# A change to a kernel

A Trainium2 kernel in Tile. Each change is traced through the code before it is run; then its result is given, and at the end why.

## The inputs

From the reference program:

~~~python
D_MODEL = 1024
BATCH = 1
SEQ = 512
DEPTH = 1
CHUNK = 64
QBLK = 128
N_MIXERS = 4
N_MEM = 256
ATT_HEADS = 16
ATT_HD = D_MODEL // ATT_HEADS
ML_HEADS = 4
ML_DK = D_MODEL // 2 // ML_HEADS
ML_DV = D_MODEL // ML_HEADS
GLA_HEADS = 4
GLA_DK = D_MODEL // 2 // GLA_HEADS
GLA_DV = D_MODEL // GLA_HEADS
GLA_RANK = 16
GLA_TAU = 16.0
XA_HEADS = 4
XA_HD = D_MODEL // XA_HEADS
D_FF = 2816
CONV_W = 3
DN_ALPHA = (2.0 * DEPTH) ** 0.25
DN_BETA = (8.0 * DEPTH) ** -0.25
LN_EPS = 1e-5
RMS_EPS = 1e-6
FOX_F_BIAS = 2.0
ML_F_BIAS = 3.0
SB_IN = 3 * D_MODEL
FOX_IN = 3 * D_MODEL + ATT_HEADS
ML_WIDTHS = [ML_HEADS * ML_DK, ML_HEADS * ML_DK, ML_HEADS * ML_DV, ML_HEADS * ML_DV, ML_HEADS, ML_HEADS]
GLA_WIDTHS = [GLA_HEADS * GLA_DK, GLA_HEADS * GLA_DK, GLA_HEADS * GLA_DV, GLA_HEADS * GLA_DV, GLA_RANK]
F32 = jnp.float32
HEAD_A = 64
N_HEADS_A = 8
C_A = N_HEADS_A * HEAD_A
R_DECAY = 64
R_ICLR = 64
R_VRES = 32
GN_EPS = HEAD_A * 1e-5
C_B = 512
C_C = 512
N_POOL_GROUPS = 4
def setup_inputs(seed=0):
    out = dict(first_inputs(seed))
    for name, value in second_inputs(seed + 1).items():
        if name != "x":
            out[name + "_2"] = value
    return out
def setup_inputs(seed=0):
    import zlib
    import numpy as np
    out = dict(_drawn_inputs(seed))
    spreads = {}
    factors = {'ffn_conv_b': 4.148,
     'rwkv_w_up_2': 28.766,
     'rwkv_a0_2': 4.333,
     'rwkv_k_k_2': 13.595,
     'rwkv_gn_b_2': 7.606,
     'rwkv_k_a_2': 2.693}
    for name, (base, spread) in spreads.items():
        noise = np.random.default_rng([zlib.crc32(name.encode()), seed]).standard_normal(out[name].shape)
        drawn = base * np.exp(spread * noise) if base else spread * noise
        out[name] = __import__('jax').numpy.asarray(drawn.astype(out[name].dtype))
    for name, factor in factors.items():
        out[name] = (out[name] * factor).astype(out[name].dtype)
    return out
~~~

## The kernel

This version passes the check below. Parts that the changes do not touch are left out, as marked.

~~~python
import math
from contextlib import ExitStack
import concourse.bass as bass
import concourse.tile as tile
from concourse import mybir
from concourse._compat import with_exitstack
from concourse.masks import make_identity
F32 = mybir.dt.float32
F32R = mybir.dt.float32r
I32 = mybir.dt.int32
AF = mybir.ActivationFunctionType
ALU = mybir.AluOpType
PSUM = bass.MemoryType.PSUM
P = 128
S = 512
D = 1024
KC = D // P
NT = S // P
M = 256
HD = 64
NPAIR = 8
FF = 2816
NF = FF // P
ALPHA = 2.0 ** 0.25
LN_EPS = 1e-5
RMS_EPS = 1e-6
MAGIC = 0x5F3759DF
COLS = {}
# ... lines 29 to 35 left out
GN_EPS = 64e-5
def f32(ap):
    return ap.bitcast(F32)
class Split:
    def __init__(self, hi, lo):
        self.hi, self.lo = hi, lo
@with_exitstack
def model_kernel(ctx: ExitStack, tc: tile.TileContext, a: dict, out: bass.AP, dbg: dict):
    nc = tc.nc
    stop = dbg.get("stop")
    V, G, A, T = nc.vector, nc.gpsimd, nc.scalar, nc.tensor
    ctx.enter_context(tc.manual_schedule())
    const = ctx.enter_context(tc.tile_pool(name="const", bufs=1))
    wp = ctx.enter_context(tc.tile_pool(name="wp", bufs=1))
    big = ctx.enter_context(tc.tile_pool(name="big", bufs=1))
    sm = ctx.enter_context(tc.tile_pool(name="sm", bufs=1))
    psp = ctx.enter_context(tc.tile_pool(name="psp", bufs=1, space=PSUM))
    ALLS = slice(None)
    tok = lambda t: slice(t * P, (t + 1) * P)
# ... lines 55 to 57 left out
    def bank(tag, name, shape=None):
        return psp.tile(shape or [P, S], F32, tag=tag, bufs={"g": 3, "a": 2, "b": 2, "c": 1}[tag], name=name)
    def bigt(name, shape, dt=F32R):
        return big.tile(shape, dt, tag="B", bufs=5, name=name)
    def big_split(name, shape):
        return Split(bigt(name + "h", shape), bigt(name + "l", shape))
    def sub(s, *idx):
        return Split(s.hi[idx], s.lo[idx])
    units = []
# ... lines 67 to 69 left out
    RAW, CONV = 2, 4
    ahead, lo_ring = [3], [V]
    def w_load():
        i = loaded[0]
        if i >= len(units) or i >= conved[0] + RAW:
            return False
        raws[i] = wp.tile([P, 1024], F32, tag="wr", bufs=RAW, name="wr")
        nc.sync.dma_start(raws[i], units[i])
        loaded[0] += 1
        return True
    def w_conv():
# ... lines 81 to 90 left out
        else:
            w = Split(wp.tile([P, 1024], F32R, tag="wh", bufs=CONV, name="wh"),
                      wp.tile([P, 1024], F32R, tag="wl", bufs=CONV, name="wl"))
# ... lines 94 to 101 left out
    def w_take():
        i = taken[0]
        taken[0] += 1
        while i not in ready:
            w_load()
            if not w_conv():
                assert i in ready, "no room for the weights"
        return ready.pop(i)
    def w_done(n=1):
        freed[0] += n
    def pump():
        w_load()
        if conved[0] < taken[0] + ahead[0]:
            w_conv()
        w_load()
    def view(w, k, n):
        return Split(w.hi.rearrange("p (k n) -> p k n", k=k, n=n), w.lo.rearrange("p (k n) -> p k n", k=k, n=n))
    back = []
    clock = [0]
    QUANT = dbg.get("quant", 1700)
    def tick():
        pump()
        for b in list(back):
            if b[1] > 0:
                b[1] -= 1
                continue
            try:
                b[1] = (next(b[0]) or 1) - 1
            except StopIteration:
                back.remove(b)
    def drain():
        while back:
            tick()
    def until(done):
        while not done():
            tick()
    def beside(gen, wait=0):
        back.append([gen, wait])
    def mm(ps, l, r, start, stop):
        T.matmul(ps, l, r, start=start, stop=stop)
        clock[0] += max(r.shape[-1], 256) / 2.4
        if clock[0] >= QUANT:
            clock[0] = 0
            return True
        return False
    def mm3(ps, pairs, start=True, stop=True, ticks=True):
        n = len(pairs)
        for z in range(3):
            for j, (l, r) in enumerate(pairs):
                due = mm(ps, (l.hi, l.hi, l.lo)[z], (r.hi, r.lo, r.hi)[z], start=start and z == 0 and j == 0,
                         stop=stop and z == 2 and j == n - 1)
                if due and ticks:
                    tick()
    def split_from(ps, hi, lo):
        A.copy(hi, ps)
        V.tensor_tensor(lo, ps, f32(hi), ALU.subtract)
    def split_to(x, hi, lo):
        A.copy(hi, x)
        G.tensor_tensor(lo, x, f32(hi), ALU.subtract)
        return Split(hi, lo)
    def gemm_T(ps, w, x, t0=0, t1=S):
        wv = view(w, KC, P)
        mm3(ps, [(sub(wv, ALLS, k), sub(x, ALLS, k, slice(t0, t1))) for k in range(KC)])
    def chunk(x, n=S, tag="g"):
        ps = bank(tag, "ps_chunk")
        gemm_T(ps[:, 0:n], w_take(), x, 0, n)
        w_done()
        return ps
    def chunks_by_halves(tags, x, between):
        pss = [bank(t, "ps_lead") for t in tags]
        ws = [w_take() for _ in tags]
        for h in range(2):
            for c, (ps, w) in enumerate(zip(pss, ws)):
                gemm_T(ps[:, h * 256:(h + 1) * 256], w, x, h * 256, (h + 1) * 256)
                if h == 0:
                    between(c)
                else:
                    w_done()
        return pss
    def rsqrt(v, eps):
        n = v.shape[1]
        new = lambda name: sm.tile([P, n], F32, tag=f"rs{n}", bufs=12, name=name)
        ve, nv, y, t = new("rs_v"), new("rs_n"), new("rs_y"), new("rs_t")
        V.tensor_scalar(ve, v, eps, None, ALU.add)
        V.tensor_scalar(nv, v, eps, -0.5, ALU.add, ALU.mult)
        V.tensor_scalar(y.bitcast(I32), ve.bitcast(I32), -0.5, float(MAGIC), ALU.mult, ALU.add)
        for _ in range(3):
            if n == 1:
                V.scalar_tensor_tensor(t, y, nv, y, ALU.mult, ALU.mult)
            else:
                V.tensor_tensor(t, y, y, ALU.mult)
                V.tensor_tensor(t, t, nv, ALU.mult)
            V.scalar_tensor_tensor(y, t, 1.5, y, ALU.add, ALU.mult)
        return y
    def col(name, j=0, n=1):
        o = COLS[name] + j
        return colp[:, o:o + n]
    def row_param(make, src, name):
        t = make(name, [P, D])
        nc.sync.dma_start(t, src.partition_broadcast(P))
        return t
    parts = [(0, 14), (14, 22)]
    def rows_units(name, *steps):
        for n, cs in steps:
            for c in cs:
                if n:
                    spare_units.add(len(units))
                units.append(a[name][n, c])
    for hp in range(NPAIR):
        qk = [a["w_qk"][hp], a["w_qk"][NPAIR + hp]]
        v = lambda g: [a["w_v"][g, 0], a["w_v"][g, 1]]
        units += qk + v(0) if hp == 0 else qk + v((hp + 1) // 2) if hp % 2 and hp < 7 else qk
    units += [a["w_xk"][c] for c in range(8)]
# ... lines 215 to 217 left out
    rows_units("w_xo", (0, range(3)), (1, range(3)), (0, [3]), (1, [3]))
    for f0, f1 in parts:
        units += [a["w_ff"][j] for c in range(f0, f1) for j in (c, NF + c)]
        if f1 == NF:
            rows_units("w_dn", *[(n, range(f0 // 2, f1 // 2)) for n in range(2)])
        else:
            units += [a["w_dn"][n, c] for n in range(2) for c in range(f0 // 2, f1 // 2)]
    units += [a["w_in"][16]]
    units += [a["w_in"][4 * n + p] for p in (0, 1) for n in range(3)]
    units += [a["w_in"][c + i] for i in range(4) for c in (21, 25, 17, 29)]
    merge_units = lambda n: [u for d in range(0, 8, 2)
                             for u in (a["w_in"][41 + 8 * n + d], a["w_br"][n, d // 2], a["w_in"][42 + 8 * n + d])]
    units += merge_units(1)
# ... lines 231 to 240 left out
    at = at_ctx.enter_context(tc.tile_pool(name="at", bufs=1))
    def att(tag, bufs, name, shape=None, dt=F32):
        return at.tile(shape or [P, S], dt, tag=tag, bufs=bufs, name=name)
    def load_x(k):
        x_raw[k] = att("w", 5, "xr")
        nc.scalar.dma_start(x_raw[k], a["xT"][k])
    def conv_x(k):
        xr = x_raw.pop(k)
        A.copy(xT.hi[:, k], xr)
        V.tensor_tensor(xT.lo[:, k], xr, f32(xT.hi[:, k]), ALU.subtract)
    om = const.tile([P, 17], F32, name="om")
    oka = const.tile([P, 4], F32, name="oka")
    bd1 = const.tile([P, 2, HD], F32, name="bd1")
    tri = const.tile([P, 2, 32], F32, name="tri")
    wup = const.tile([P, 512], F32, name="wup")
    def small_constants():
        V.tensor_scalar(om, col("mu", 0, 17), -1.0, 1.0, ALU.mult, ALU.add)
        V.tensor_scalar(oka, col("k_a", 0, 4), -1.0, 1.0, ALU.mult, ALU.add)
        nc.sync.dma_start(wup[0:64], a["w_up"])
        nc.sync.dma_start(wup[64:128], a["a_up"])
# ... lines 261 to 282 left out
    colp = const.tile([P, a["cols"].shape[1]], F32, name="colp")
    nc.sync.dma_start(colp, a["cols"])
    ident = const.tile([P, P], F32, name="ident")
    make_identity(nc, ident)
    masks = at.tile([P, 3, S], F32, name="masks")
# ... lines 288 to 291 left out
    def gemm_qk():
        ps = chunk(xT)
        r = Split(att("qk", 8, "qkh", dt=F32R), att("qk", 8, "qkl", dt=F32R))
        split_from(ps, r.hi, r.lo)
        return r
    vws = []
    def gemm_v(vs, t):
        if not vws:
            vws.extend(view(w_take(), 4, 256) for _ in range(2))
        ps = bank("g", "ps_v", [P, 2, 2, HD])
        mm3(ps.rearrange("p a b d -> p (a b d)"),
            [(sub(xT, ALLS, k, tok(t)), sub(vws[k // 4], ALLS, k % 4)) for k in range(KC)])
        if t == NT - 1:
            vws.clear()
# ... lines 306 to 310 left out
    def attention(hp, q, k, vs):
        w, wT = {}, {}
        def scores(ps, e, i, o):
            n = (i + 1) * P
            mm3(ps[:, o:o + n], [(sub(q, hrow(e), tok(i)), sub(k, hrow(e), slice(0, n)))], ticks=False)
        def weights_of(pss, m):
            keep = att("keep", 2, "keep")
            n = S // len(pss)
            for j, ps in enumerate(pss):
                A.activation(keep[:, j * n:(j + 1) * n], ps[:, 0:n], AF.Sigmoid, scale=-0.125)
            r = att("r", 2, "r")
            V.tensor_tensor_scan(r[:, ::-1], keep[:, ::-1], masks[:, m, ::-1], 1.0, ALU.mult, ALU.max)
            t = att("w", 5, "w")
            G.tensor_tensor(t[:, 0:S - 1], r[:, 1:S], r[:, 0:S - 1], ALU.subtract)
            zero = {0: t[:, 127:512:384], 1: t[:, 511:512], 2: t[:, 255:512:256]}[m]
            G.memset(zero, 0.0)
            return t
        def group(parts):
            ps = bank("b", "ps_t", [P, 4, P])
            s = Split(att("wth", 5, "wth", dt=F32R), att("wtl", 5, "wtl", dt=F32R))
            for n, (e, i, j) in enumerate(parts):
                src, o = w[e, i]
                T.transpose(ps[:, n], src[:, o + j * P:o + (j + 1) * P], ident)
                wT.setdefault((e, j), (s, n))
            split_from(ps.rearrange("p a b -> p (a b)"), s.hi, s.lo)
        pss = [bank("a", "ps_s") for _ in range(2)]
        for e in range(2):
            scores(pss[e], e, 1, 0)
        t = weights_of(pss, 2)
        w[0, 1], w[1, 1] = (t, 0), (t, 256)
        yield
# ... lines 342 to 352 left out
        def values(e):
            ps = bank("c", "ps_o")
            for j in range(4):
                s, n = wT[e, j]
                wid = (4 - j) * P
                lhs = vs[j][:, hp % 2, 2 * e:2 * e + 2, :].rearrange("p a d -> p (a d)")
                for z, part in enumerate((s.hi, s.lo)):
                    T.matmul(ps[:, j * P:S], lhs, part[:, n * P:n * P + wid],
                             start=(j == 0 and z == 0), stop=(j == 3 and z == 1))
            own, oth = hrow(e), hrow(1 - e)
            A.copy(tmp[own], ps[oth])
            V.tensor_tensor(y[own], ps[own], tmp[own], ALU.add)
        group([(0, i, 0) for i in range(4)])
        group([(0, 1, 1), (0, 2, 1), (0, 3, 1), (0, 3, 3)])
# ... lines 367 to 377 left out
    def load_mem():
        raws = []
        for i in range(4):
            raws.append(att("v", 8, "mr", [P, 2, M]))
            nc.sync.dma_start(raws[i], a["memT"][2 * i:2 * i + 2].rearrange("k p m -> p k m"))
        yield 4
        for i, r in enumerate(raws):
            d = (ALLS, slice(2 * i, 2 * i + 2))
            A.copy(memT.hi[d], r)
            V.tensor_tensor(memT.lo[d], r, f32(memT.hi[d]), ALU.subtract)
            yield
    vs = {0: [], 1: [], 2: [], 3: []}
    for hp in range(NPAIR):
        if hp == 7:
            memT = bigt("memT", [P, 2, KC, M])
            memT = Split(memT[:, 0], memT[:, 1])
            beside(load_mem())
        if hp and hp % 2 == 0:
            for t in (2, 3):
# ... lines 397 to 402 left out
        elif hp % 2 and hp < 7:
            for t in (0, 1):
                gemm_v(vs[(hp + 1) // 2], t)
        drain()
        beside(attention(hp, q, k, vs[hp // 2]))
    small_constants()
    kT = bigt("kT", [P, 2, KC, M])
    kT = Split(kT[:, 0], kT[:, 1])
    hres = bigt("hres", [P, NT, D], F32)
    for t in range(NT):
        nc.sync.dma_start(hres[:, t], a["x"][t])
    for c in range(KC):
        ps = chunk(memT, M)
        split_from(ps[:, 0:M], kT.hi[:, c], kT.lo[:, c])
    drain()
    def dump(tiles):
        for k, t in enumerate(tiles):
            nc.sync.dma_start(out[k], t)
    if stop == "y1":
        for k in range(NPAIR):
            t = att("keep", 2, "dbg")
            V.tensor_tensor(t, f32(yT.hi[:, k]), f32(yT.lo[:, k]), ALU.add)
            nc.sync.dma_start(out[k], t)
        at_ctx.close()
# ... lines 427 to 429 left out
    def half(t, n):
        return hres[:, t, n * 512:(n + 1) * 512]
    def row_stats(t, n):
        if n == 0:
            stats[t] = sm.tile([P, 2, 6], F32, tag="bn", bufs=4, name="bn")
        V.bn_stats(stats[t][:, n], half(t, n))
    def add_residual(ps, t, n, scale=ALPHA):
        if scale is None:
            V.tensor_tensor(half(t, n), half(t, n), ps, ALU.add)
        else:
            V.scalar_tensor_tensor(half(t, n), half(t, n), scale, ps, ALU.mult, ALU.add)
    def moments(t):
        mv = sm.tile([P, 2], F32, tag="mv", bufs=4, name="mv")
        V.bn_aggr(mv, stats[t])
        return mv
    def layer_norm(pool, t, g, b):
        mv = moments(t)
        rs = rsqrt(mv[:, 1:2], LN_EPS)
        tmp = pool.tile([P, D], F32, tag="lnt", bufs=1, name="lnt")
        V.scalar_tensor_tensor(tmp, hres[:, t], mv[:, 0:1], g, ALU.subtract, ALU.mult)
        V.scalar_tensor_tensor(hres[:, t], tmp, rs, b, ALU.mult, ALU.add)
    def to_T(src, hT, t, c, diag=None):
        ps = bank("b", "ps_hT", [P, 4, P])
        for k in range(4):
            s = src[:, (4 * c + k) * P:(4 * c + k + 1) * P]
            if diag is None:
                T.transpose(ps[:, k], s, ident)
            else:
                T.matmul(ps[:, k], s, diag, start=True, stop=True)
        d = (ALLS, slice(4 * c, 4 * c + 4), tok(t))
        split_from(ps, hT.hi[d], hT.lo[d])
    PLAN = [((0, 1), 0, 0, 8), ((0,), 1, 0, 8), ((1,), 1, 0, 8)] + [((t,), n, 0, 8) for t in (2, 3) for n in range(2)]
    def gemm_rows(x, finish, room, plan=PLAN):
        spare.extend(room)
        ahead[0] = 4
        ws = {}
        pss = {}
        for step in plan:
            if callable(step):
                step()
                continue
            ts, n, k0, k1 = step
            for k in range(k0, k1):
                if (n, k // 2) not in ws:
                    ws[n, k // 2] = view(w_take(), 2, 512)
                for t in ts:
                    if k == 0:
                        pss[t, n] = bank("g", "ps_rows")
                    mm3(pss[t, n], [(sub(x(k), ALLS, tok(t)), sub(ws[n, k // 2], ALLS, k % 2))], start=k == 0, stop=k == 7)
                if k % 2 and n == 0 and ts[-1] == 3:
                    w_done()
            if len(ws) == 8:
                lo_ring[0] = G
            if k1 == 8:
                for t in ts:
                    finish(t, n, pss.pop((t, n)))
        ahead[0], lo_ring[0] = 3, V
    def spare_in(h, l):
        h, l = (x.rearrange("p a b -> p (a b)").rearrange("p (u n) -> p u n", n=1024) for x in (h, l))
        return [Split(h[:, i], l[:, i]) for i in range(4)]
    turned = set()
    def turn(src, hT, t, diag=None):
        for c in range(2):
            to_T(src, hT(), t, c, diag)
            if c == 0:
                yield
        turned.add(t)
    xa_ctx = ExitStack()
    xa = xa_ctx.enter_context(tc.tile_pool(name="xa", bufs=1))
    def four(name, shape, dt=F32):
        return xa.tile(shape, dt, tag="four", bufs=2, name=name)
    ln_g, ln_b = row_param(four, a["ln_g"][0], "ln_g"), row_param(four, a["ln_b"][0], "ln_b")
    xa_big = lambda name: xa.tile([P, KC, S], F32R, tag="hT", bufs=2, name=name)
    hT = Split(xa_big("h1Th"), xa_big("h1Tl"))
    def finish_norm(pool, gb, hT):
        def finish(t, n, ps):
            add_residual(ps, t, n)
            row_stats(t, n)
            if n == 1:
                layer_norm(pool, t, *gb)
                beside(turn(hres[:, t], hT, t), 4)
        return finish
    def eight(name, shape):
        return xa.tile(shape, F32R, tag="eight", bufs=2, name=name)
    gemm_rows(lambda k: sub(yT, ALLS, k), finish_norm(xa, (ln_g, ln_b), lambda: hT),
              spare_in(eight("wxh", [P, 8, 512]), eight("wxl", [P, 8, 512])))
    vm = eight("vm", [P, 2, 2, D])
    vm = Split(vm[:, 0], vm[:, 1])
    for n in range(2):
        ws = [view(w_take(), 2, 512) for _ in range(4)]
        pss = [bank(t, "ps_v2") for t in ("gg", "gc")[n]]
        for k in range(KC):
            for m in range(2):
                mm3(pss[m], [(sub(memT, ALLS, k, tok(m)), sub(ws[k // 2], ALLS, k % 2))], start=k == 0, stop=k == KC - 1)
            if k % 2:
                w_done()
        for m in range(2):
            d = (ALLS, m, slice(n * 512, (n + 1) * 512))
            split_from(pss[m], vm.hi[d], vm.lo[d])
    if stop == "h1":
        dump([hres[:, t] for t in range(NT)])
# ... lines 531 to 534 left out
    def memory_head(h):
        pT = Split(four("pTh", [P, 2, S], F32R), four("pTl", [P, 2, S], F32R))
        prs = []
        for t0 in (0, 2):
            ps = bank("a", "ps_z", [P, 2, M])
            for u in range(2):
                mm3(ps[:, u], [(sub(qT, ALLS, 2 * h + c, tok(t0 + u)), sub(kT, ALLS, 2 * h + c)) for c in range(2)],
                    ticks=False)
            mx, nm, sums, ri = (sm.tile([P, 2], F32, tag=n, bufs=4, name=n) for n in ("mx", "nm", "sums", "ri"))
            V.reduce_max(mx, ps, mybir.AxisListType.X)
            V.tensor_scalar(nm, mx, -1.0 / 16, None, ALU.mult)
            e = xa.tile([P, 2, M], F32, tag="e", bufs=2, name="e")
# ... lines 547 to 553 left out
        for t0, pr in zip((0, 2), prs):
            ps = bank("b", "ps_pT", [P, 2, 2, P])
            for u in range(2):
                for m in range(2):
                    T.transpose(ps[:, m, u], pr[:, u, m * P:(m + 1) * P], ident)
            d = (ALLS, ALLS, slice(t0 * P, (t0 + 2) * P))
            split_from(ps.rearrange("p m u t -> p m (u t)"), pT.hi[d], pT.lo[d])
            yield
        for c in range(2):
            ps = bank("ca"[c], "ps_o2")
            o = h * 256 + c * P
            mm3(ps, [(sub(vm, ALLS, m, slice(o, o + P)), sub(pT, ALLS, m)) for m in range(2)], ticks=False)
            split_from(ps, oT[2 * h + c].hi, oT[2 * h + c].lo)
    for i, t in enumerate((bigt("oT0", [P, 4, 2, S]), eight("oT1", [P, 4, 2, S]))):
        for c in range(4):
            oT[4 * i + c] = Split(t[:, c, 0], t[:, c, 1])
    def in_turn(gens, n):
        for i in range(n):
            while len(gens) == i:
                yield
            yield from gens[i]
            yield
    heads = []
    until(lambda: len(turned) == NT)
    turned.clear()
    for c in range(KC):
        ps = chunk(hT)
        split_from(ps, qT.hi[:, c], qT.lo[:, c])
        if c % 2:
            heads.append(memory_head(c // 2))
            if c == 1:
                beside(in_turn(heads, 4))
    gb = []
    def after_heads():
        drain()
        gb.extend(row_param(four, a[n][1], n) for n in ("ln_g", "ln_b"))
    room = spare_in(xa_big("wxh"), xa_big("wxl"))
    h2 = {}
    def h2T():
        if not h2:
            h2["t"] = big_split("h2T", [P, KC, S])
        return h2["t"]
    gemm_rows(lambda k: oT[k], finish_norm(xa, gb, h2T), room,
              [((0, 1), 0, 0, 6), ((0,), 1, 0, 6), after_heads, ((0, 1), 0, 6, 8), ((0,), 1, 6, 8)] + PLAN[2:])
    hT = h2T()
    if stop == "h2":
        dump([hres[:, t] for t in range(NT)])
        xa_ctx.close()
        return
    xa_ctx.close()
    ff_ctx = ExitStack()
    ff = ff_ctx.enter_context(tc.tile_pool(name="ff", bufs=1))
    ff_row = lambda n, s: ff.tile(s, F32, name=n)
    ln_g, ln_b = (row_param(ff_row, a[n][2], n) for n in ("ln_g", "ln_b"))
    pre = row_param(ff_row, a["pre_w"][0], "pre")
    dram = ctx.enter_context(tc.tile_pool(name="dram", bufs=1, space=bass.MemoryType.DRAM))
    x2 = dram.tile([NT, P, D], F32, name="x2")
    h3 = {}
    def h3T():
        if not h3:
            h3["t"] = big_split("h3T", [P, KC, S])
        return h3["t"]
    gv = {}
    gv_big = {}
    def conv(j, ps):
        cw = lambda r: col(f"ffw{r}", j)
        c = ff.tile([P, S], F32, tag="c", bufs=3, name="c")
        A.activation(c, ps, AF.Identity, scale=cw(2), bias=col("ffb", j))
        for r in (1, 0):
            V.scalar_tensor_tensor(c[:, 2 - r:S], ps[:, 0:S - 2 + r], cw(r), c[:, 2 - r:S], ALU.mult, ALU.add)
        return c
    def gated(f, cg, cv):
        A.activation(cg, cg, AF.Gelu_apprx_tanh)
        G.tensor_tensor(cv, cg, cv, ALU.mult)
        if f < 8:
            if f % 4 == 0:
                gv_big[f // 4] = bigt("gvb", [P, 4, 2, S])
            g = gv_big[f // 4][:, f % 4]
        else:
            g = ff.tile([P, 2, S], F32R, tag="gv", bufs=8, name="gv")
        gv[f] = split_to(cv, g[:, 0], g[:, 1])
    def halves_ready(c):
        if c == 3:
            until(lambda: len(turned) == NT)
    until(lambda: {0, 1} <= turned)
    lead = chunks_by_halves("ggga", hT, halves_ready)
    turned.clear()
    for pi, (f0, f1) in enumerate(parts):
        for f in range(f0, f1):
            cs = []
            for isv in range(2):
                ps = lead.pop(0) if lead else chunk(hT)
                cs.append(conv(f + NF * isv, ps))
            gated(f, *cs)
        last = pi == 1
        def finish_down(t, n, ps):
            add_residual(ps, t, n, None if last else ALPHA)
            if last:
                row_stats(t, n)
                if n == 1:
                    layer_norm(ff, t, ln_g, ln_b)
                    if stop != "x2":
                        beside(second_in(t, *second_norm(t)), 4)
        def second_norm(t):
            nc.sync.dma_start(x2[t], hres[:, t])
            sq = ff.tile([P, D], F32, tag="sq", bufs=1, name="sq")
            ms = sm.tile([P, 1], F32, tag="ms", bufs=4, name="ms")
            A.activation(sq, hres[:, t], AF.Square, accum_out=ms)
            hp = ff.tile([P, D], F32, tag="hp", bufs=2, name="hp")
            G.tensor_tensor(hp, hres[:, t], pre, ALU.mult)
            return ms, hp
        def second_in(t, ms, hp):
            ms2 = sm.tile([P, 1], F32, tag="ms2", bufs=4, name="ms2")
            V.tensor_scalar(ms2, ms, 1.0 / D, None, ALU.mult)
            nx = rsqrt(ms2, RMS_EPS)
            diag = ff.tile([P, P], F32, tag="diag", bufs=2, name="diag")
            V.tensor_scalar(diag, ident, nx, None, ALU.mult)
            yield 2
            yield from turn(hp, h3T, t, diag)
        if last:
            gemm_rows(lambda k: gv[f0 + k], finish_down, spare_in(bigt("wxh", [P, 8, 512]), bigt("wxl", [P, 8, 512])))
        else:
            for n in range(2):
                pss = [bank(t, "ps_d") for t in ("aabb" if n == 0 else "gggc")]
                for f in range(f0, f1):
                    if (f - f0) % 2 == 0:
                        w = view(w_take(), 2, 512)
                    for t in range(NT):
                        mm3(pss[t], [(sub(gv[f], ALLS, tok(t)), sub(w, ALLS, (f - f0) % 2))], start=f == f0, stop=f == f1 - 1)
                    if (f - f0) % 2:
                        w_done()
                for t in range(NT):
                    finish_down(t, n, pss[t])
    if stop == "x2":
        dump([hres[:, t] for t in range(NT)])
        ff_ctx.close()
        return
    until(lambda: {0, 1} <= turned)
    hT = h3T()
    lead = chunks_by_halves("ggga", hT, halves_ready)
    drain()
    ff_ctx.close()
    b2 = ctx.enter_context(tc.tile_pool(name="b2", bufs=1))
    def slot(name, shape=None, dt=F32):
        return b2.tile(shape or [P, S], dt, tag="p", bufs=26, name=name)
    def temp(name, shape=None, dt=F32):
        return b2.tile(shape or [P, S], dt, tag="e", bufs=4, name=name)
    def quad(name, shape, dt=F32):
        return b2.tile(shape, dt, tag="q4", bufs=3, name=name)
    reset = b2.tile([P, 16, 32], F32, name="reset")
    G.memset(reset, 1.0)
    G.memset(reset[:, :, 0:1], 0.0)
    def proj_in():
        return lead.pop(0) if lead else chunk(hT)
    def shifted(j, name, make):
        ps = proj_in()
        s = make(name)
        A.activation(s, ps, AF.Identity, scale=om[:, j:j + 1])
        V.scalar_tensor_tensor(s[:, 1:S], ps[:, 0:S - 1], col("mu", j), s[:, 1:S], ALU.mult, ALU.add)
        return s
    def silu(x, name, ps=False):
        sg = temp(name + "_s")
        A.activation(sg, x, AF.Sigmoid)
        (V if ps else G).tensor_tensor(sg, x, sg, ALU.mult)
        return sg
    NB2 = 2
    misc = bigt("misc", [P, 16, 2, P], F32)
    ar = misc[:, 0:8].rearrange("p (q z h) e d -> p q z (h e d)", q=2, z=2)
    u = misc[:, 8:12]
    st = [misc[:, 12 + z] for z in range(2)]
    dk = misc[:, 14]
    wa = b2.tile([P, S], F32, name="wa")
    pc = b2.tile([P, NB2, 16, 1], F32, name="pc")
    rkv, bvs, keep = {}, {}, {}
    def rwkv_pair(p, ab):
        r, k, v = rkv.pop(p)
        q = p % NB2
        sg, ai = slot("sg"), slot("ai")
        for z, (o, b) in enumerate(((sg, "w0"), (ai, "a0"))):
            ps = bank("b", "ps_wa")
            T.matmul(ps, wup[hrow(z), tok(p)], wa[hrow(z)], start=True, stop=True)
            A.activation(o, ps, AF.Sigmoid, bias=col(b, p))
        sq = slot("sq")
        A.activation(sq, k, AF.Square, scale=col("k_k", p))
        cs = slot("cs")
        V.tensor_tensor_scan(cs, reset.rearrange("p c t -> p (c t)"), sg, 0.0, ALU.mult, ALU.add)
        yield 2
        ps = bank("b", "ps_ss")
        for t in range(NT):
            T.matmul(ps[:, 2 * t:2 * t + 2], sq[:, tok(t)], bd1[:, :, 0], start=True, stop=True)
        ss = sm.tile([P, 8], F32, tag="ss", bufs=2, name="ss")
        V.tensor_scalar(ss, ps[:, 0:8], 1e-24, None, ALU.max)
        ri = rsqrt(ss, 0.0)
        rb = slot("rb", [P, 8, HD])
        A.copy(rb, ri.unsqueeze(2).to_broadcast([P, 8, HD]))
        km = slot("km")
        A.activation(km, ai, AF.Identity, scale=col("k_a", p), bias=oka[:, p:p + 1])
        G.tensor_tensor(km, k, km, ALU.mult)
        dec = b2.tile([P, 16, 33], F32, tag="dec", bufs=1, name="dec")
        G.memset(dec[:, :, 0:1], 1.0)
        A.activation(dec[:, :, 1:33], c3(cs), AF.Exp, scale=-C0)
        inv = slot("inv")
        A.activation(inv, cs, AF.Exp, scale=C0)
        yield 2
        ps = bank("b", "ps_ri")
        for t in range(NT):
            T.transpose(ps[:, tok(t)], rb[:, 2 * t:2 * t + 2].rearrange("p a b -> p (a b)"), ident)
        kk = slot("kk")
        V.scalar_tensor_tensor(kk, k, col("k_k", p), ps, ALU.mult, ALU.mult)
        rk = slot("rk")
        V.scalar_tensor_tensor(rk, r, col("r_k", p), km, ALU.mult, ALU.mult)
        G.tensor_copy(pc[:, q], dec[:, :, 32:33])
        V.tensor_tensor(c3(ar[:, q, 0]), c3(kk), dec[:, :, 0:32], ALU.mult)
        G.tensor_tensor(c3(ar[:, q, 1]), c3(r), dec[:, :, 1:33], ALU.mult)
        yield 2
        ps = bank("b", "ps_rk")
        T.matmul(ps, bd1.rearrange("p a b -> p (a b)"), rk, start=True, stop=True)
        bv = slot("bv")
        V.tensor_tensor(bv, ps, v, ALU.mult)
        bvs[p] = bv
        bt, kt = slot("bt"), slot("kt")
        V.scalar_tensor_tensor(bt, kk, -1.0, ai, ALU.mult, ALU.mult)
        V.tensor_tensor(bt, bt, inv, ALU.mult)
        G.tensor_tensor(kt, km, inv, ALU.mult)
        last = pc[:, q].to_broadcast([P, 16, 32])
        bh, kh = slot("bh"), slot("kh")
        V.tensor_tensor(c3(bh), c3(bt), last, ALU.mult)
        G.tensor_tensor(c3(kh), c3(kt), last, ALU.mult)
        yield 2
        toks = []
        def tokens(n, src):
            ps = bank("b", "ps_tok", [P, 4, P])
            for t in range(NT):
                T.transpose(ps[:, t], src[:, tok(t)], ident)
            o = slot(f"tok{n}", [P, NT, P])
            A.copy(o, ps)
            toks.append(o)
        aa, arr = slot("aa", [P, 2, 2, NT, 32]), slot("arr", [P, 2, 2, NT, 32])
        for e in range(2):
            tokens(e, (ar[:, q, 0], v)[e])
# ... lines 794 to 813 left out
    def rwkv_steps(b):
        pairs = (2 * b, 2 * b + 1)
        ab = quad("ab", [64, 32, 32])
        for p in pairs:
            while p not in rkv:
                yield
            yield from rwkv_pair(p, ab)
        xt = quad("xt", [64, 32, 32])
        G.memset(xt, 0.0)
        G.memset(xt.rearrange("p j i -> p (j i)")[:, 0::33], 1.0)
        yield
        for j in range(31):
            n = 31 - j
            tm = b2.tile([64, 256], F32, tag="tm", bufs=1, name="tm")[:, 0:(j + 1) * n].rearrange("p (c i) -> p c i", i=n)
            V.tensor_tensor(tm, ab[:, j:j + 1, j + 1:32].to_broadcast([64, j + 1, n]),
                            xt[:, 0:j + 1, j:j + 1].to_broadcast([64, j + 1, n]), ALU.mult)
            V.tensor_tensor(xt[:, 0:j + 1, j + 1:32], xt[:, 0:j + 1, j + 1:32], tm, ALU.add)
            if j % 3 == 2:
                yield
# ... lines 833 to 838 left out
        def chunk_values(p):
            (at_, vt, bht, kht), aa, arr = keep[p]
            ps = bank("b", "ps_av", [P, NT, 2, HD])
            for t in range(NT):
                for e in range(2):
                    for c in range(4):
                        T.matmul(ps[rows(c), t, e], aa[rows(c), e, 1, t], vt[rows(c), t, hrow(e)], start=True, stop=True)
            avs[p] = slot("av", [P, NT, P])
            A.copy(avs[p], ps.rearrange("p t e d -> p t (e d)"))
        def chunk_solve(p, n):
            src = keep[p][0][0] if n == 0 else avs.pop(p)
            ps = bank("b", "ps_wu", [P, NT, 2, HD])
            for t in range(NT):
# ... lines 852 to 855 left out
            if n == 0:
                w1s[p] = slot("w1", [P, NT, P])
                A.copy(w1s[p], ps)
            else:
                V.tensor_copy(u[:, :, p % NB2], ps)
        def chunk_turn(p):
            w1t[p] = slot("w1t")
            ps = bank("b", "ps_w1t")
            for t in range(NT):
                T.transpose(ps[:, tok(t)], w1s[p][:, t], ident)
            A.copy(w1t[p], ps)
            del w1s[p]
# ... lines 868 to 879 left out
        def outputs(g):
            t, c = divmod(g, 4)
            s0 = st[g % 2]
            for q, p in enumerate(pairs):
                (at_, vt, bht, kht), aa, arr = keep[p]
                T.matmul(y[rows(c), q], ar[:, q, 1, 32 * g:32 * g + 32], s0[:, q], start=True, stop=False)
                for e in range(2):
                    T.matmul(y[rows(c), q, hrow(e)], arr[rows(c), e, 0, t], u[rows(c), t, q, hrow(e)],
                             start=False, stop=False)
                    T.matmul(y[rows(c), q, hrow(e)], arr[rows(c), e, 1, t], vt[rows(c), t, hrow(e)],
                             start=False, stop=e == 1)
        for g in range(16):
            t, c = divmod(g, 4)
            s0, s1 = st[g % 2], st[1 - g % 2]
            if g:
                ps = bank("a", "ps_u", [P, NB2, P])
                for q, p in enumerate(pairs):
                    T.matmul(ps[rows(c), q], w1t[p][:, 32 * g:32 * g + 32], s0[:, q], start=True, stop=True)
                V.tensor_tensor(u[rows(c), t], ps[rows(c)], u[rows(c), t], ALU.add)
                G.tensor_tensor(dk, s0, pc[:, :, g].to_broadcast([P, NB2, P]), ALU.mult)
                yield
            if g < 15:
                ps = bank("a", "ps_st", [P, NB2, HD])
                for q, p in enumerate(pairs):
                    (at_, vt, bht, kht), aa, arr = keep[p]
                    for e in range(2):
                        T.matmul(ps[hrow(e), q], kht[rows(c), t, hrow(e)], vt[rows(c), t, hrow(e)], start=True, stop=False)
                        T.matmul(ps[hrow(e), q], bht[rows(c), t, hrow(e)], u[rows(c), t, q, hrow(e)], start=False, stop=True)
                for e in range(2):
                    d = s1[hrow(e), :, hrow(e)]
                    if g:
                        V.tensor_tensor(d, ps[hrow(e)], dk[hrow(e), :, hrow(e)], ALU.add)
                    else:
                        V.tensor_copy(d, ps[hrow(e)])
            if c == 0:
                y = bank("c", "ps_y", [P, NB2, P])
            outputs(g)
            yield
            if c < 3:
                continue
            mv = sm.tile([P, 4, 2], F32, tag="gmv", bufs=2, name="gmv")
            for i in range(4):
                bs = sm.tile([P, 6], F32, tag="gbs", bufs=4, name="gbs")
                V.bn_stats(bs, y[:, i // 2, hrow(i % 2)])
                V.bn_aggr(mv[:, i], bs)
            yt = u[:, t].rearrange("p q (e d) -> p (q e) d", e=2)
            V.tensor_tensor(yt, y.rearrange("p q (e d) -> p (q e) d", e=2), mv[:, :, 0:1].to_broadcast([P, 4, HD]),
                            ALU.subtract)
            va = sm.tile([P, 4], F32, tag="gva", bufs=2, name="gva")
            V.tensor_copy(va, mv[:, :, 1])
            ri = rsqrt(va, GN_EPS)
            G.tensor_tensor(yt, yt, ri.unsqueeze(2).to_broadcast([P, 4, HD]), ALU.mult)
        yield
        for q, p in enumerate(pairs):
            ps = bank("b", "ps_yT")
            for t in range(NT):
                T.transpose(ps[:, tok(t)], u[:, t, q], ident)
            V.scalar_tensor_tensor(bvs[p], ps, col("gn_w", p), bvs[p], ALU.mult, ALU.add)
            yield
    ycur = {}
    def new_y(name):
        ycur["t"] = bigt(name, [P, 2, 4, S])
    def y_split(i, x):
        split_to(x, ycur["t"][:, 0, i], ycur["t"][:, 1, i])
    def rwkv_out(p):
        z = shifted(12 + p, "z", temp)
        zs = silu(z, "z")
        o = temp("yo")
        V.scalar_tensor_tensor(o, bvs[p], col("gn_b", p), zs, ALU.add, ALU.mult)
        ya[p] = split_to(o, slot("yah", dt=F32R), slot("yal", dt=F32R))
    def short_conv(i):
        ps = proj_in()
        cu = temp("cu")
        A.copy(cu, ps)
        ps = proj_in()
        V.tensor_tensor(cu, ps, cu, ALU.mult)
        y = temp("cy")
        A.activation(y, cu, AF.Identity, scale=col("cw2", i))
        for r in (1, 0):
            V.scalar_tensor_tensor(y[:, 2 - r:S], cu[:, 0:S - 2 + r], col(f"cw{r}", i), y[:, 2 - r:S], ALU.mult, ALU.add)
        ps = proj_in()
        V.tensor_tensor(y, ps, y, ALU.mult)
        zs = silu(proj_in(), "cz", ps=True)
        G.tensor_tensor(y, y, zs, ALU.mult)
        y_split(i, y)
    def pool(i, pw):
        win = 2 << i
        ps = proj_in()
        x = temp("pu")
        A.copy(x, ps)
        s = x
        w = 1
        while w < win:
            s2 = temp("ps2")
            G.tensor_tensor(s2[:, w:S], s[:, w:S], s[:, 0:S - w], ALU.add)
            V.tensor_copy(s2[:, 0:w], s[:, 0:w])
            s, w = s2, 2 * w
        V.scalar_tensor_tensor(s[:, win - 1:S], s[:, win - 1:S], 1.0 / win, x[:, win - 1:S], ALU.mult, ALU.subtract)
        V.tensor_tensor(s[:, 0:win - 1], s[:, 0:win - 1], col("inv", 0, win - 1), ALU.mult)
        V.tensor_tensor(s[:, 0:win - 1], s[:, 0:win - 1], x[:, 0:win - 1], ALU.subtract)
        h = split_to(s, temp("plh", dt=F32R), temp("pll", dt=F32R))
        zs = silu(proj_in(), "pz", ps=True)
        ps = bank("g", "ps_mix")
        mm3(ps, [(sub(pw, ALLS, i), h)])
        V.scalar_tensor_tensor(zs, ps, col("pool_scale", i), zs, ALU.mult, ALU.mult)
        y_split(i, zs)
    def merge(n):
        if "t" not in mT:
            mT["t"] = bigt("merged", [P, KC, S], F32)
        merged = mT["t"]
        y = [sub(Split(ycur["t"][:, 0], ycur["t"][:, 1]), ALLS, i) for i in range(4)] if n else ya
        for d in range(KC):
            ps = proj_in()
            g = temp("gate")
            A.activation(g, ps, AF.Sigmoid)
            if d % 2 == 0:
                w = w_take()
            wv = Split(*[x.rearrange("p (c k n) -> p c k n", c=2, k=4) for x in (w.hi, w.lo)])
            ps = bank("g", "ps_br")
            mm3(ps, [(sub(wv, ALLS, d % 2, k), y[k]) for k in range(4)])
            if d % 2:
                w_done()
            if n == 1:
                V.tensor_tensor(merged[:, d], ps, g, ALU.mult)
            else:
                V.tensor_tensor(g, ps, g, ALU.mult)
                G.tensor_tensor(merged[:, d], merged[:, d], g, ALU.add)
            if n == 0:
                fin(d)
    mT = {}
    ya = [None] * 4
    ps = proj_in()
    A.activation(wa, ps, AF.Identity, scale=om[:, 16:17])
    V.scalar_tensor_tensor(wa[:, 1:S], ps[:, 0:S - 1], col("mu", 16), wa[:, 1:S], ALU.mult, ALU.add)
    A.activation(wa[0:64], wa[0:64], AF.Tanh)
    def rwkv_in(b):
        drain()
        beside(rwkv_steps(b))
        for p in (2 * b, 2 * b + 1):
            rkv[p] = tuple(shifted(4 * n + p, "rkv"[n], slot) for n in range(3))
    rwkv_in(0)
    new_y("yb")
    for i in range(4):
        short_conv(i)
    merge(1)
    rwkv_in(1)
    pw_raw = temp("pw_raw", [P, 4, P])
    nc.sync.dma_start(pw_raw, a["pool_w"].rearrange("g c d -> c g d"))
    pw = quad("pw", [P, 2, 4, P], F32R)
    pw = split_to(pw_raw, pw[:, 0], pw[:, 1])
    new_y("yp")
    for i in range(4):
        pool(i, pw)
    merge(2)
    drain()
    for p in range(4):
        rwkv_out(p)
    if stop == "ya":
        for p in range(4):
            t = slot("dbg")
            V.tensor_tensor(t, f32(ya[p].hi), f32(ya[p].lo), ALU.add)
            nc.sync.dma_start(out[p], t)
        return
    mg = {}
    def fin(d):
        if not mg:
            mg["s"] = big_split("mg", [P, KC, S])
        A.copy(mg["s"].hi[:, d], mT["t"][:, d])
        G.tensor_tensor(mg["s"].lo[:, d], mT["t"][:, d], f32(mg["s"].hi[:, d]), ALU.subtract)
    post = quad("post", [P, D])
    nc.sync.dma_start(post, a["post_w"][0].partition_broadcast(P))
    merge(0)
    xr = bigt("xr", [P, NT, D], F32)
    for t in range(NT):
        nc.sync.dma_start(xr[:, t], x2[t])
    oh = [slot(f"oh{t}") for t in range(NT)]
    def finish_out(t, n, ps):
        if n == 0:
            stats[t] = sm.tile([P, 2, 6], F32, tag="bn", bufs=4, name="bn")
            A.copy(oh[t], ps)
        V.bn_stats(stats[t][:, n], ps)
        if n == 0:
            return
        mv = moments(t)
        ms = sm.tile([P, 1], F32, tag="ms", bufs=4, name="ms")
        V.scalar_tensor_tensor(ms, mv[:, 0:1], mv[:, 0:1], mv[:, 1:2], ALU.mult, ALU.add)
        rs = rsqrt(ms, RMS_EPS)
        for z, src in ((0, oh[t]), (1, ps)):
            cs = slice(512 * z, 512 * z + 512)
            f = temp("fin")
            V.scalar_tensor_tensor(f, src, rs, post[:, cs], ALU.mult, ALU.mult)
            (V if z else G).tensor_tensor(f, f, xr[:, t, cs], ALU.add)
            nc.sync.dma_start(out[0, tok(t), cs], f)
    gemm_rows(lambda k: sub(mg["s"], ALLS, k), finish_out, spare_in(bigt("wxh", [P, 8, 512]), bigt("wxl", [P, 8, 512])))
def pack(inputs):
    import numpy as np
    i = {k: np.asarray(v) for k, v in inputs.items()}
    r = {}
    def cols(w):
        k, n = w.shape
        return w.reshape(k // P, P, n // P, P).transpose(2, 1, 0, 3).reshape(n // P, P, k)
    def rows(w, n, kc):
        k, m = w.shape
        return w.reshape(k // (P * kc), kc, P, m // n, n).transpose(3, 0, 2, 1, 4).reshape(m // n, k // (P * kc), P, kc * n)
    def tok(x):
        return x.T.reshape(x.shape[1] // P, P, x.shape[0])
    x, mem = i["x"][0], i["mem"][0]
    r["xT"] = tok(x)
    r["x"] = x.reshape(NT, P, D)
    r["memT"] = tok(mem)
    sb = i["sb_win"][0]
    r["w_qk"] = cols(sb[:, :2 * D])
# ... lines 1092 to 1098 left out
    r["w_dn"] = rows(i["ffn_down"][0], 512, 2)
    s = lambda n: i[n + "_2"][0]
    cw = s("conv_w")
    vecs = [i["ffn_conv"][0, 0, 0], i["ffn_conv"][0, 1, 0], i["ffn_conv"][0, 2, 0], i["ffn_conv_b"][0],
# ... lines 1103 to 1117 left out
def build(nc, arrays, out_shape, dbg):
    args = {n: nc.dram_tensor(f"in_{n}_dram", v.shape, mybir.dt.from_np(v.dtype), kind="ExternalInput").ap()
            for n, v in arrays.items()}
    out = nc.dram_tensor("out_0_dram", out_shape, F32, kind="ExternalOutput").ap()
    with tile.TileContext(nc) as tc:
        model_kernel(tc, args, out, dbg)
def kernel(**inputs):
    import concourse.bacc as _bacc
    from concourse.bass_utils import run_bass_kernel_spmd as _run
    nc = _bacc.Bacc("TRN2", target_bir_lowering=False, num_devices=1)
    arrays = pack(inputs)
    build(nc, arrays, (1, S, D), {})
    r = _run(nc, [{f"in_{n}_dram": v for n, v in arrays.items()}], core_ids=[0])
    return r.results[0]["out_0_dram"]
~~~

## The check

Each version is built for the chip and then run in the instruction-level simulator with its race detector on. The run must end, and the outputs must be finite and agree with the reference within bounds. A version can fail by a data race, a semaphore race, a deadlock, NaN or inf, wrong values, a read of memory that it has not written, or a refusal by the build. The simulator fills memory that was never written with NaN and refuses most reads of bytes that still belong to an earlier tile. Tile gives a tile its slot at its first write; tiles of one tag take their slots in the order in which the code first writes them, while other ready work may be reordered; a deadlock over slots is found when the kernel is built.

## Change 1, to the kernel above

~~~diff
--- before.py
+++ after.py
@@ -617,7 +617,7 @@
     gv_big = {}
     def conv(j, ps):
         cw = lambda r: col(f"ffw{r}", j)
-        c = ff.tile([P, S], F32, tag="c", bufs=3, name="c")
+        c = ff.tile([P, S], F32, tag="c", bufs=6, name="c")
         A.activation(c, ps, AF.Identity, scale=cw(2), bias=col("ffb", j))
         for r in (1, 0):
             V.scalar_tensor_tensor(c[:, 2 - r:S], ps[:, 0:S - 2 + r], cw(r), c[:, 2 - r:S], ALU.mult, ALU.add)
@@ -625,6 +625,7 @@
     def gated(f, cg, cv):
         A.activation(cg, cg, AF.Gelu_apprx_tanh)
         G.tensor_tensor(cv, cg, cv, ALU.mult)
+        yield 2
         if f < 8:
             if f % 4 == 0:
                 gv_big[f // 4] = bigt("gvb", [P, 4, 2, S])
@@ -644,8 +645,11 @@
             for isv in range(2):
                 ps = lead.pop(0) if lead else chunk(hT)
                 cs.append(conv(f + NF * isv, ps))
-            gated(f, *cs)
+            beside(gated(f, *cs))
         last = pi == 1
+        def gated_of(f):
+            until(lambda: f in gv)
+            return gv[f]
         def finish_down(t, n, ps):
             add_residual(ps, t, n, None if last else ALPHA)
             if last:
@@ -671,7 +675,7 @@
             yield 2
             yield from turn(hp, h3T, t, diag)
         if last:
-            gemm_rows(lambda k: gv[f0 + k], finish_down, spare_in(bigt("wxh", [P, 8, 512]), bigt("wxl", [P, 8, 512])))
+            gemm_rows(lambda k: gated_of(f0 + k), finish_down, spare_in(bigt("wxh", [P, 8, 512]), bigt("wxl", [P, 8, 512])))
         else:
             for n in range(2):
                 pss = [bank(t, "ps_d") for t in ("aabb" if n == 0 else "gggc")]
@@ -679,7 +683,7 @@
                     if (f - f0) % 2 == 0:
                         w = view(w_take(), 2, 512)
                     for t in range(NT):
-                        mm3(pss[t], [(sub(gv[f], ALLS, tok(t)), sub(w, ALLS, (f - f0) % 2))], start=f == f0, stop=f == f1 - 1)
+                        mm3(pss[t], [(sub(gated_of(f), ALLS, tok(t)), sub(w, ALLS, (f - f0) % 2))], start=f == f0, stop=f == f1 - 1)
                     if (f - f0) % 2:
                         w_done()
                 for t in range(NT):
@@ -711,8 +715,8 @@
         A.activation(s, ps, AF.Identity, scale=om[:, j:j + 1])
         V.scalar_tensor_tensor(s[:, 1:S], ps[:, 0:S - 1], col("mu", j), s[:, 1:S], ALU.mult, ALU.add)
         return s
-    def silu(x, name, ps=False):
-        sg = temp(name + "_s")
+    def silu(x, name, ps=False, make=temp):
+        sg = make(name + "_s")
         A.activation(sg, x, AF.Sigmoid)
         (V if ps else G).tensor_tensor(sg, x, sg, ALU.mult)
         return sg
@@ -936,16 +940,14 @@
                 T.transpose(ps[:, tok(t)], u[:, t, q], ident)
             V.scalar_tensor_tensor(bvs[p], ps, col("gn_w", p), bvs[p], ALU.mult, ALU.add)
             yield
-    ycur = {}
+    ycur, zss = {}, {}
     def new_y(name):
         ycur["t"] = bigt(name, [P, 2, 4, S])
     def y_split(i, x):
         split_to(x, ycur["t"][:, 0, i], ycur["t"][:, 1, i])
     def rwkv_out(p):
-        z = shifted(12 + p, "z", temp)
-        zs = silu(z, "z")
         o = temp("yo")
-        V.scalar_tensor_tensor(o, bvs[p], col("gn_b", p), zs, ALU.add, ALU.mult)
+        V.scalar_tensor_tensor(o, bvs[p], col("gn_b", p), zss.pop(p), ALU.add, ALU.mult)
         ya[p] = split_to(o, slot("yah", dt=F32R), slot("yal", dt=F32R))
     def short_conv(i):
         ps = proj_in()
@@ -1012,11 +1014,13 @@
     A.activation(wa, ps, AF.Identity, scale=om[:, 16:17])
     V.scalar_tensor_tensor(wa[:, 1:S], ps[:, 0:S - 1], col("mu", 16), wa[:, 1:S], ALU.mult, ALU.add)
     A.activation(wa[0:64], wa[0:64], AF.Tanh)
+    def rwkv_all():
+        for b in range(2):
+            yield from rwkv_steps(b)
     def rwkv_in(b):
-        drain()
-        beside(rwkv_steps(b))
         for p in (2 * b, 2 * b + 1):
             rkv[p] = tuple(shifted(4 * n + p, "rkv"[n], slot) for n in range(3))
+    beside(rwkv_all())
     rwkv_in(0)
     new_y("yb")
     for i in range(4):
@@ -1031,6 +1035,9 @@
     for i in range(4):
         pool(i, pw)
     merge(2)
+    for p in range(4):
+        z = shifted(12 + p, "z", temp)
+        zss[p] = silu(z, "z", make=slot)
     drain()
     for p in range(4):
         rwkv_out(p)
~~~

### Trace

1. The diff, hunk by hunk.
 - `conv`: tag "c" in `ff` goes from 3 to 6 buffers of 2 KiB.
 - `gated`: becomes a generator, with `yield 2` between the GpSimd multiply and the `gv` split.
 - FF loop: `beside(gated(f, *cs))`; new `gated_of(f)` ticks until `gv[f]` exists.
 - Both down-projections read `gated_of`.
 - `silu` gains `make`. `rwkv_out` takes its gate from `zss`.
 - `rwkv_all` chains the two `rwkv_steps`, and the `drain()` in `rwkv_in` goes.
 - After `merge(2)`, four z chunks fill `zss` from tag "p" (26 buffers) before `drain()`.

2. Space for "c". `ff` now holds 12 KiB of rows, c 12, gv 8×4=32, lnt 4, sq 4, hp 8, diag 1: 73 KiB. The later `b2` pool holds 26×2=52, e 8, q4 12, reset 2, wa 2, dec about 2, tm 1: about 79 KiB, beside the same const, wp, big and sm pools. `ff` stays the smaller of the two, so the growth fits. `b2` is unchanged in size.

3. Does the delayed `gated` ever run out of c slots? A 512-wide matmul adds 213.3 to `clock`, and 8 of them reach 1700, so a 24-matmul chunk gives 3 ticks. For a new generator, tick 1 runs Gelu and the multiply and sets `b[1]=1`; tick 2 decrements it; tick 3 runs the split and removes the entry. First trips: `lead` holds four banks, so f=0 and f=1 are convolved without a tick (4 c tiles). The first chunk of f=2 gives 3 ticks, which finish both generators before c tile 5. Middle trip, f=7: after two convs, the next chunk's 3 ticks finish it before the next conv. At most 4 c tiles are live, out of 6.

4. Order of the `gv` writes. `list(back)` is walked in order, so generator 0 makes `gv_big[0]` before generator 1 indexes it, and 4 precedes 5. Tag "B" then holds h2T hi, h2T lo, hres and two gvb: 5 of 5, the same set as before. Part 0 writes gv tiles f=8..13 (6). Part 1 writes 14..21: two go into free slots, the rest into slots whose readers, the first down-projection, were already traced.

5. Could `gated_of` loop for ever, or read early? At f=13 the generator is still in `back` when the down-projection begins. Reads of f=0..12 find their entries. `until(lambda: f in gv)` ticks, and `gv[f]` is assigned in the same step as `split_to`, so the matmul is traced after both writes. In part 1, `gated_of(21)` behaves alike at k=7. Ticks taken inside the argument run only `pump` and the pending `gated`: part 0 has no `turn` in flight, because `halves_ready` waited for all four. The "aabb" banks are therefore not asked for by another generator. `gated` touches no PSUM. The room rule in `w_conv` is partly left out; in the printed lines, `pump` calls it on the same counters as before.

6. Does `ff` close over live work? The `drain()` before `ff_ctx.close()` is kept, and both parts consumed every `gv` before it.

7. Weights order. `proj_in` takes units in sequence. The z chunks used to come straight after `merge(2)`, in `rwkv_out(0..3)`, and they still come straight after `merge(2)`, p=0..3. Nothing takes a weight between them, so each z gets its own unit.

8. The removed `drain()` in `rwkv_in(0)`: `back` is empty there from the earlier drain. `rwkv_all` starts before `rkv[0]` exists, but `while p not in rkv: yield` holds it, and the first three projections come from `lead` without ticks.

9. The removed drain in `rwkv_in(1)`. Ticks up to it: 9 for rkv[1], 16 chunks ×3=48 for short_conv, 8×(3+1.5)=36 for merge(1): 93. Block 0 needs four printed `yield 2` per pair plus left-out ones, about 24 for both pairs, 11 for the inversion, some 10 for the solves, 31 for the g loop and 3 at the end: near 80. It is probably finished. If it is not, it is in the g loop. Does tag "p" then overflow? Kept per pair are at most 4 token tiles, aa, arr and bv: at most 14 for two; w1t adds 2, making at most 16. The six new r, k, v make at most 22, under 26. Even the solve stage, with av and w1s added, makes about 26 at most, and it lies well before tick 93.

10. Shared storage across blocks: `ar`, `u`, `st`, `dk` and `pc` are indexed by p % 2. Could block 1 overwrite them while block 0 reads? `yield from rwkv_steps(b)` starts b=1 only after b=0 returns, so the code order is block by block, and the dependence tracking orders the engines. Local dictionaries such as `avs` cannot mix for the same reason. Tag "q4" (3): in the printed lines pw, ab and xt of block 1 while it runs, with block 0's ab and xt dead once its solves are traced.

11. The four z chunks beside block 1. Block 1 starts near tick 102; the z chunks run about ticks 172 to 184, some 70 ticks in, so in its g loop or past it. Slots: keep at most 12, bvs of both blocks 4, w1t 2, zss 4: at most 22. At the solve stage it would be at most 12+4+6+4=26, still not over. PSUM: z uses tag "g" while the generator uses a, b and c, as it does during merges. The z tile in "e" is released after the GpSimd multiply; GpSimd reads only SBUF there, which is legal.

12. After `drain()`, `rwkv_out` holds bvs 4, zss 4 and yah/yal 8: 16 slots. `bvs[p]` has its last write in the drained generator. `zss.pop(p)` finds keys 0..3, all written. `mg` needs two "B" slots beside h3T hi, lo and merged; misc and yp are dead, since the drain precedes `merge(0)`.

13. Values: every operation keeps its operands, and only positions move. The riskiest new access is the allocation of `zss` and of `rkv[2..3]` in tag "p" while a block is running; `tag="p", bufs=26` covers the 22 counted, though left-out lines of `rwkv_pair` and `rwkv_steps` could hold a few more. For the delayed gate, `until(lambda: f in gv)` closes the read. No fault was found; the forecast is a pass, with a slot deadlock as the residual risk.

Verdict before the run: it passes the check (chance of passing: 84 in 100).

### Result

The version passed the check.

## Why change 1 passed

A near version deadlocked:

~~~text
DeadlockException: Deadlock detected!
Tile c_4419 (needed by I-4420, InstActivation from kernel.py::621) is waiting for a slot of tag 'c' (without tag= or offset=, a tile's tag is its name) of pool 'ff' (bufs=3); all of that tag's slots are held by c_4407, c_4411, c_4415.
Tile wr_4432 (needed by I-4433, InstDMACopy from kernel.py::77) is waiting for a slot of tag 'wr' (without tag= or offset=, a tile's tag is its name) of pool 'wp' (bufs=2); all of that tag's slots are held by wr_4359, wr_4397.
If the tiles on a line above must be live at the same time, raise bufs= for their tag or give some of them another tag.
  line 1136, in kernel: build(nc, arrays, (1, S, D), {})
[cut]
~~~

From that version to this one:

~~~diff
--- before.py
+++ after.py
@@ -618,5 +618,5 @@
     def conv(j, ps):
         cw = lambda r: col(f"ffw{r}", j)
-        c = ff.tile([P, S], F32, tag="c", bufs=3, name="c")
+        c = ff.tile([P, S], F32, tag="c", bufs=6, name="c")
         A.activation(c, ps, AF.Identity, scale=cw(2), bias=col("ffb", j))
         for r in (1, 0):
~~~

The change delays `gated`, so its Gelu and multiply are traced only when a tick resumes the generator. At the start, `lead = chunks_by_halves("ggga", hT, halves_ready)` supplies four finished banks. Because of `lead.pop(0) if lead else chunk(hT)`, f=0 and f=1 are convolved with no matmul and no tick. Four `c` tiles are therefore first written before any reader that could release one is traced.

With `bufs=3` that is one too many. The near version's message names `c_4419` waiting for slots held by `c_4407`, `c_4411` and `c_4415`. The ids step by four, which fits one tile plus the three instructions of `conv`, with no Gelu between them. These are likely the four lead tiles. The waiting I-4420 is an activation, and the Gelu that would help free the slots comes after it on the same engine. The `wr_4432` line is likely a follow-on, since the weights behind it cannot move.

`bufs=6` leaves room for all four. Afterwards each `chunk(hT)` has 24 matmuls of 213.3 against 1700, which gives 3 ticks. A generator needs exactly 3, so at most 4 tiles are live. The old direct call `gated(f, *cs)` kept three buffers safe by tracing the readers at once. The slot rule comes from the task's text and the message.

On a chip. No chip run of this version is shown, and a pass in the simulator leaves that open.

The trace in hindsight. The forecast was right. Step 3 decided it: four `c` tiles come from `lead` without a tick, and 3 ticks per later chunk finish each generator. The near version's deadlock confirms that three slots do not suffice, and the pass shows that six do. Step 7 rested on the unchanged order of the takes, not on the left-out unit lists. Steps 9 and 11 rested on left-out lines of `rwkv_pair` and `rwkv_steps`, with guesses such as "about 24 for both pairs", of which the printed `yield 2` lines give 16. The pass settles that tag "p" with 26 slots does not deadlock here. It does not settle the tick estimates or whether block 0 had ended at tick 93.

To carry over. When, under `tc.manual_schedule()`, a tile's last readers move into a generator resumed by ticks, count the tiles of its tag first written before the tick that traces those readers, including a lead-in served from finished banks, and compare that count with `bufs`.
